# A change to a kernel

A Trainium2 kernel in Tile for eight cores. Each change is traced through the code before it is run; then its result is given, and at the end why.

## The inputs

From the reference program:

~~~python
D_MODEL = 2048
BATCH = 1
SEQ = 256
DEPTH = 2
EPS = 1e-6
D_FF = 4 * D_MODEL
GLA_HEADS = 4
GLA_DK = 128
GLA_DV = 256
GLA_GATE_RANK = 16
GLA_GATE_TAU = 16.0
GLA_CHUNK = 64
MOBA_HEADS = 8
MOBA_HD = 128
MOBA_BLOCK = 256
MOBA_TOPK = 3
MOBA_Q_CHUNK = 16
FOX_HEADS = 8
FOX_HD = 128
FOX_Q_BLOCK = 128
HGRN_HEADS = 8
HGRN_DK = 128
HGRN_DV = 128
HGRN_CHUNK = 64
EVEN_SIZES = (GLA_HEADS * GLA_DK, GLA_HEADS * GLA_DK, GLA_HEADS * GLA_DV, GLA_HEADS * GLA_DV, GLA_GATE_RANK,
              MOBA_HEADS * MOBA_HD, MOBA_HEADS * MOBA_HD, MOBA_HEADS * MOBA_HD)
EVEN_IN = 4 * GLA_HEADS * GLA_DK // 2 + 2 * GLA_HEADS * GLA_DV + GLA_GATE_RANK + 3 * MOBA_HEADS * MOBA_HD
EVEN_MIX = GLA_HEADS * GLA_DV + MOBA_HEADS * MOBA_HD
ODD_SIZES = (FOX_HEADS * FOX_HD, FOX_HEADS * FOX_HD, FOX_HEADS * FOX_HD, FOX_HEADS,
             HGRN_HEADS * HGRN_DK, HGRN_HEADS * HGRN_DK, HGRN_HEADS * HGRN_DV, HGRN_HEADS * HGRN_DV)
N_EVEN = (DEPTH + 1) // 2
N_ODD = DEPTH // 2
def setup_float32(seed: int = 0) -> dict:
    key = jax.random.key(0)
    ks = jax.random.split(key, 24)
    def nrm(k, shape, scale):
        return jax.random.normal(k, shape, F32) * scale
    def gain(k, shape):
        return 1.0 + 0.02 * jax.random.normal(k, shape, F32)
    return {
        "x": nrm(ks[0], (BATCH, SEQ, D_MODEL), 1.0),
        "ev_norm_mix": gain(ks[1], (N_EVEN, D_MODEL)),
        "ev_w_in": nrm(ks[2], (N_EVEN, D_MODEL, EVEN_IN), D_MODEL ** -0.5),
        "ev_gla_gate_w2": nrm(ks[3], (N_EVEN, GLA_GATE_RANK, GLA_HEADS * GLA_DK), GLA_GATE_RANK ** -0.5),
        "ev_gla_gate_b": nrm(ks[4], (N_EVEN, GLA_HEADS * GLA_DK), 0.1),
        "ev_gla_out_norm": gain(ks[5], (N_EVEN, GLA_DV)),
        "ev_w_out": nrm(ks[6], (N_EVEN, EVEN_MIX, D_MODEL), EVEN_MIX ** -0.5),
        "ev_norm_mlp": gain(ks[7], (N_EVEN, D_MODEL)),
        "ev_w_up": nrm(ks[8], (N_EVEN, D_MODEL, D_FF), D_MODEL ** -0.5),
        "ev_w_down": nrm(ks[9], (N_EVEN, D_FF, D_MODEL), D_FF ** -0.5),
        "od_norm_mix": gain(ks[10], (N_ODD, D_MODEL)),
        "od_w_in": nrm(ks[11], (N_ODD, D_MODEL, ODD_IN), D_MODEL ** -0.5),
        "od_fox_fgate_b": nrm(ks[12], (N_ODD, FOX_HEADS), 0.1),
        "od_hgrn_out_norm": gain(ks[13], (N_ODD, HGRN_DV)),
        "od_w_out": nrm(ks[14], (N_ODD, ODD_MIX, D_MODEL), ODD_MIX ** -0.5),
        "od_norm_mlp": gain(ks[15], (N_ODD, D_MODEL)),
        "od_w_up": nrm(ks[16], (N_ODD, D_MODEL, D_FF), D_MODEL ** -0.5),
        "od_w_down": nrm(ks[17], (N_ODD, D_FF, D_MODEL), D_FF ** -0.5),
        "hgrn_lb_raw": nrm(ks[18], (DEPTH, HGRN_HEADS * HGRN_DK), 0.1),
        "final_norm": gain(ks[19], (D_MODEL,)),
    }
def setup_float32(seed=0):
    import zlib
    import numpy as np
    out = dict(_drawn_inputs(seed))
    spreads = {}
    factors = {'ev_norm_mix': 2.694,
     'ev_gla_gate_b': 2.996,
     'ev_gla_out_norm': 6.095,
     'ev_norm_mlp': 3.018,
     'od_norm_mix': 5.65,
     'od_fox_fgate_b': 40.765,
     'od_hgrn_out_norm': 25.285,
     'od_norm_mlp': 15.767,
     'hgrn_lb_raw': 8.0,
     'final_norm': 24.712}
    for name, (base, spread) in spreads.items():
        noise = np.random.default_rng([zlib.crc32(name.encode()), seed]).standard_normal(out[name].shape)
        drawn = base * np.exp(spread * noise) if base else spread * noise
        out[name] = __import__('jax').numpy.asarray(drawn.astype(out[name].dtype))
    for name, factor in factors.items():
        out[name] = (out[name] * factor).astype(out[name].dtype)
    return out
def setup_inputs():
    return {k: jnp.asarray(v).astype(jnp.bfloat16) for k, v in setup_float32(0).items()}
~~~

## The kernel

This version passes the check below. Parts that the changes do not touch are left out, as marked.

~~~python
import numpy as np
import ml_dtypes
from concourse import mybir, bass
import concourse.tile as tile
BF = mybir.dt.bfloat16
F32 = mybir.dt.float32
AF = mybir.ActivationFunctionType
ALU = mybir.AluOpType
AX = mybir.AxisListType
RG = [list(range(8))]
NEG = -1.0e30
SC = 128.0 ** -0.5
def input_shard_spec():
    a = ("core_a", "core_b", "hbm")
    h = ("core_a", "core_b")
    return {
        "ev_gla_gate_w2": (None, None, h),
        "ev_gla_gate_b": (None, h),
        "ev_gla_out_norm": (None, "hbm"),
        "ev_w_out": (None, None, a),
        "ev_norm_mlp": (None, a),
        "ev_w_up": (None, None, a),
# ... lines 23 to 32 left out
def _tables():
    T = 128
    i = np.arange(T)
    s, t = i[:, None], i[None, :]
    W = np.zeros((T, 9, T), np.float32)
    M = np.zeros((T, 8, T), np.float32)
# ... lines 39 to 47 left out
    U = (s <= t).astype(np.float32)
# ... lines 49 to 59 left out
def kernel(tc, ins, outs):
# ... lines 61 to 73 left out
    ):
        K = Kern(tc, nc, ins, out, wp, cp, sp, pp, pid)
        K.consts(identf_d, identb_d, bfc_d, slopes_d)
        K.run()
class Kern:
    def __init__(self, tc, nc, ins, out, wp, cp, sp, pp, pid):
        self.tc, self.nc, self.ins, self.out = tc, nc, ins, out
        self.wp, self.cp, self.sp, self.pp, self.pid = wp, cp, sp, pp, pid
        self.wdmas = []
        self.depth = 3
    def acc(self, name, dt=F32, n=512):
        return self.pp.tile([128, n], dt, name=name, tag="acc", bufs=4)
    def big(self, name):
        return self.pp.tile([128, 512], F32, name=name, tag="big", bufs=2)
    def misc(self, name, dt=F32, n=512):
        return self.pp.tile([128, n], dt, name=name, tag="misc", bufs=2)
    def consts(self, identf_d, identb_d, bfc_d, slopes_d):
        nc, cp, sp, ins = self.nc, self.cp, self.sp, self.ins
        self.x = []
        for h in range(2):
            t = sp.tile([128, 2048], BF, name="xh", tag=f"part{h}")
            self.x.append(t)
        nc.sync.dma_start(out=self.x[0][:], in_=ins["x"][0, 0:128, :])
        self.identb = cp.tile([128, 128], BF, name="identb")
        nc.sync.dma_start(out=self.identb[:], in_=identb_d[:, :])
        g16 = cp.tile([16, 128], BF, name="g16")
        nc.scalar.dma_start(out=g16[:], in_=ins["ev_norm_mix"][0].rearrange("(k p) -> k p", p=128))
        nc.scalar.preload_act_table_set("natural_log_exp_and_others")
        self.identf = cp.tile([128, 128], F32, name="identf")
        nc.scalar.dma_start(out=self.identf[:], in_=identf_d[:, :])
        self.onesf = cp.tile([128, 128], F32, name="onesf")
        nc.vector.memset(self.onesf[:], 1.0)
        self.onesb = cp.tile([128, 128], BF, name="onesb")
        nc.vector.memset(self.onesb[:], 1.0)
        self.eps = cp.tile([128, 1], F32, name="eps")
        nc.vector.memset(self.eps[:], 1e-6)
        self.one = cp.tile([128, 1], F32, name="one")
# ... lines 111 to 114 left out
    def warm(self, n):
        ps = self.big("warm")
        for i in range(n):
            self.nc.tensor.matmul(ps[:, 0:128], lhsT=self.onesb[:], rhs=self.onesb[:], start=True, stop=True)
    def x_gain(self):
        nc, cp = self.nc, self.cp
        pg = self.misc("pg16", BF, 1024)
        nc.tensor.transpose(pg[:, 0:16], self.g16[:], self.identb[0:16, 0:16])
        self.g0 = cp.tile([128, 16], F32, name="g0")
        nc.vector.tensor_copy(self.g0[:], pg[:, 0:16])
    def x_prep(self, half):
        nc, sp = self.nc, self.sp
        x = self.x[half]
        e = sp.tile([128, 8, 258], BF, name="hall", tag=f"hall{half}", bufs=1)
        for i in range(2):
            ps = self.acc("pxt", BF, 1024)
            for k in range(8):
                c = (i * 8 + k) * 128
                nc.tensor.transpose(ps[:, k * 128 : k * 128 + 128], x[:, c : c + 128], self.identb[:])
            n = 4 if i == 0 else 2
            nc.vector.tensor_tensor(
                e[:, 4 * i : 4 * i + n, 0:256].rearrange("p r (j t) -> p r j t", j=2),
                ps[:, 0 : n * 256].rearrange("p (r j t) -> p r j t", r=n, j=2),
                self.g0[:, 8 * i : 8 * i + 2 * n].rearrange("p (r j) -> p r j", j=2).unsqueeze(3).to_broadcast([128, n, 2, 128]),
                ALU.mult,
            )
            for k in range(2 * n, 8):
                nc.scalar.activation(e[:, 4 * i + k // 2, (k % 2) * 128 : (k % 2) * 128 + 128], ps[:, k * 128 : k * 128 + 128], AF.Copy, scale=self.g0[:, 8 * i + k : 8 * i + k + 1])
        sq = sp.tile([128, 2048], BF, name="xsq", tag=f"yall{half}0", bufs=1)
        ss = sp.tile([128, 1], F32, name="ss", tag="ss", bufs=4)
        nc.scalar.activation(sq[:], x[:], AF.Square, accum_out=ss[:])
        self.e[half] = e
        self.ss0[half] = ss
    def h_init(self, half):
        nc, sp = self.nc, self.sp
        hh = sp.tile([128, 2, 128], F32, name="h0", tag=f"h0{half}", bufs=1)
        px = self.misc("px", BF, 1024)
        for j in range(2):
            nc.tensor.transpose(px[:, j * 128 : j * 128 + 128], self.xin[:, half, j * 128 : j * 128 + 128], self.identb[:])
        nc.vector.tensor_copy(hh[:], px[:, 0:256].rearrange("p (a t) -> p a t", a=2))
        self.h[half] = hh
    def loads2(self):
        nc, cp, ins = self.nc, self.cp, self.ins
        self.w2 = cp.tile([17, 128], BF, name="w2")
        nc.gpsimd.dma_start(out=self.w2[0:16, :], in_=ins["ev_gla_gate_w2"][0])
        nc.gpsimd.dma_start(out=self.w2[16:17, :], in_=ins["ev_gla_gate_b"][0:1, :])
        self.gn = cp.tile([128, 2], BF, name="gn")
        nc.gpsimd.dma_start(out=self.gn[:, 0:1], in_=ins["ev_gla_out_norm"][0].rearrange("(p o) -> p o", o=1))
        nc.gpsimd.dma_start(out=self.gn[:, 1:2], in_=ins["od_hgrn_out_norm"][0].rearrange("(p o) -> p o", o=1))
        self.gains = cp.tile([128, 3, 2], BF, name="gains")
        for i, n in enumerate(["ev_norm_mlp", "od_norm_mix", "od_norm_mlp"]):
            nc.gpsimd.dma_start(out=self.gains[:, i, :], in_=ins[n][0].rearrange("(j p) -> p j", p=128))
        self.fb0 = cp.tile([128, 1], BF, name="fb")
        nc.gpsimd.dma_start(out=self.fb0[:], in_=ins["od_fox_fgate_b"][0:1, 0:1].to_broadcast([128, 1]))
        self.lr = cp.tile([128, 2], BF, name="lr")
        nc.gpsimd.dma_start(out=self.lr[:], in_=ins["hgrn_lb_raw"].rearrange("r p -> p r"))
    def small1(self):
        nc, cp = self.nc, self.cp
        self.gnf = cp.tile([128, 2], F32, name="gnf")
        self.after(nc.gpsimd.tensor_copy(self.gnf[:], self.gn[:]))
        self.gsel = cp.tile([128, 2], F32, name="gsel")
        nc.gpsimd.tensor_scalar(self.gsel[:], self.slope[:, 1:3], self.gnf[:, 0:1], None, ALU.mult)
        gf = cp.tile([128, 3, 2], F32, name="gf")
        nc.gpsimd.tensor_copy(gf[:], self.gains[:])
        for i in range(3):
            self.gf.append(gf[:, i, :])
    def small2(self):
        nc, cp = self.nc, self.cp
        self.alibi = cp.tile([128, 256], F32, name="alibi")
        nc.gpsimd.tensor_scalar(self.alibi[:], self.rel, self.slope[:, 0:1], None, ALU.mult)
        nc.gpsimd.tensor_tensor(self.alibi[:], self.alibi[:], self.neg, ALU.add)
    def small3(self):
        nc, cp, ins, lr = self.nc, self.cp, self.ins, self.lr
        self.fb = cp.tile([128, 1], F32, name="fbf")
        self.after(nc.gpsimd.tensor_copy(self.fb[:], self.fb0[:]))
        lf = cp.tile([128, 2], F32, name="lrf")
        self.after(nc.gpsimd.tensor_copy(lf[:], lr[:]))
        mx = cp.tile([128, 1], F32, name="lmx")
        nc.vector.tensor_tensor(mx[:], lf[:, 0:1], lf[:, 1:2], ALU.max)
        d = cp.tile([128, 2], F32, name="ld")
        nc.gpsimd.tensor_scalar(d[:], lf[:], mx[:], None, ALU.subtract)
        le = cp.tile([128, 2], F32, name="le")
        lsum = cp.tile([128, 1], F32, name="lsum")
        nc.scalar.activation(le[:], d[:], AF.Exp, accum_out=lsum[:])
        ll = cp.tile([128, 1], F32, name="lls")
        nc.scalar.activation(ll[:], lsum[:], AF.Ln)
        t = cp.tile([128, 1], F32, name="lt")
        nc.gpsimd.tensor_tensor(t[:], d[:, 1:2], ll[:], ALU.subtract)
        self.lb = cp.tile([128, 1], F32, name="lb")
        nc.scalar.activation(self.lb[:], t[:], AF.Exp)
        self.omlb = cp.tile([128, 1], F32, name="omlb")
        nc.gpsimd.tensor_scalar(self.omlb[:], self.lb[:], -1.0, 1.0, ALU.mult, ALU.add)
    def wdma(self, dst, src):
        i = self.nc.sync.dma_start(out=dst, in_=src)
        if len(self.wdmas) >= 12:
            self.tc.add_manual_dep(i.ins, self.wdmas[-self.depth].ins.name, mybir.DependencyInfo(mybir.DependencyClass.Sync, mybir.DependencyReason.DATA), reason="pace weight loads")
        self.wdmas.append(i)
        return i
    def blk(self, name, wv, off, n, slot, parts=2, dt=BF):
        t = self.wp.tile([128, 16, n], dt, name=name, tag="in" + str(slot))
        per = 16 // parts
        for c in range(parts):
            self.wdma(t[:, c * per : (c + 1) * per, :], wv[:, c * per : (c + 1) * per, bass.ds(off, n)])
        return t
    def load_tables(self, which):
        cp = self.cp
        if which == 0:
            self.Wt = cp.tile([128, 1152], BF, name="tabW")
            self.nc.scalar.dma_start(out=self.Wt[:], in_=self.bfc_d[:, 0:1152])
            self.W = self.Wt[:, :]
        elif which == 1:
            self.Mt = cp.tile([128, 1024], BF, name="tabM")
            self.wdma(self.Mt[:], self.bfc_d[:, 1152:2176])
            self.M = self.Mt[:, :]
        else:
            tb = cp.tile([128, 768], BF, name="tabR")
# ... lines 231 to 234 left out
    def load_even_in(self):
# ... lines 236 to 238 left out
        L = {}
        L["gk"] = self.blk("ev_gk", wv, 512 + h * 128, 128, 0)
        self.nc.sync.dma_start(out=self.x[1][:], in_=self.ins["x"][0, 128:256, :])
        self.slope = self.cp.tile([128, 3], F32, name="slope")
# ... lines 243 to 248 left out
        L["gg"] = self.blk("ev_gg", wv, 2048 + pid * 128, 128, 2)
        L["mk"] = self.blk("ev_mk", wv, 4112 + pid * 128, 128, 3)
        self.load_tables(2)
        self.xin = self.cp.tile([128, 2, 256], BF, name="xin")
        self.wdma(self.xin[:], self.ins["x"][0][:, bass.ds(pid * 256, 256)].rearrange("(h t) f -> t h f", t=128))
        L["mq"] = self.blk("ev_mq", wv, 3088 + pid * 128, 128, 4)
        L["mv"] = self.blk("ev_mv", wv, 5136 + pid * 128, 128, 5)
        return L
    def load_odd_in(self):
        w, pid = self.ins["od_w_in"][0], self.pid
        wv = w.rearrange("(k p) f -> p k f", p=128)
        L = {}
# ... lines 261 to 265 left out
        L["ff"] = self.blk("od_ff", wv, 3072 + pid, 1, "r", 1)
        L["fk"] = self.blk("od_fk", wv, 1024 + pid * 128, 128, 4)
        L["fq"] = self.blk("od_fq", wv, pid * 128, 128, 5)
        L["fv"] = self.blk("od_fv", wv, 2048 + pid * 128, 128, "v")
        return L
    def load_out(self, name, w):
        wv = w.rearrange("(k p) f -> p k f", p=128)
        t = self.wp.tile([128, 16, 256], BF, name=name, tag="wout")
        for c in range(2):
            self.wdma(t[:, 8 * c : 8 * c + 8, :], wv[:, 8 * c : 8 * c + 8, :])
        return t
    def load_up(self, name, w):
        wv = w.rearrange("(k p) f -> p k f", p=128)
        res = []
        for c in range(4):
            t = self.wp.tile([128, 16, 256], BF, name=f"{name}{c}", tag=f"U{c}")
            for d in range(2):
                self.wdma(t[:, 8 * d : 8 * d + 8, :], wv[:, 8 * d : 8 * d + 8, c * 256 : c * 256 + 256])
            res.append(t)
        return res
    def load_dn(self, name, w):
        wv = w.rearrange("(k p) f -> p k f", p=128)
        res = []
        for c in range(4):
            t = self.wp.tile([128, 8, 512], BF, name=f"{name}{c}", tag=f"D{c}")
            for d in range(2):
                self.wdma(t[:, 4 * d : 4 * d + 4, :], wv[:, 4 * d : 4 * d + 4, c * 512 : c * 512 + 512])
            res.append(t)
        return res
    def allgather(self, src, dst, stream):
        tc = self.tc
        with tc.collective(replica_groups=RG, shared_outs=[dst], sems=1, stream=stream) as cc:
            (r,) = cc.sems
            inc = cc.remote_dma_broadcast_einops(dst, src, remote_sem=r, repeat="R p f -> S p R f")
            cc.wait_inc(r, inc, acquire=[dst], expected_ns=None)
    def alltoall(self, src, dst, stream):
        tc = self.tc
        with tc.collective(replica_groups=RG, shared_outs=[dst], sems=1, stream=stream) as cc:
            (r,) = cc.sems
            inc = cc.remote_dma_broadcast_einops(dst, src, remote_sem=r, rearrange="R p S f -> S p R f")
            cc.wait_inc(r, inc, acquire=[dst], expected_ns=None)
    def send_a(self, h, gi, half):
        nc, sp = self.nc, self.sp
        m = sp.tile([128, 258], BF, name="hmsg", tag=f"hmsg{half}", bufs=2)
        sq = sp.tile([128, 2, 128], BF, name="hsq", tag="hsq")
        nc.scalar.activation(sq[:], h[:], AF.Square)
        for j in range(2):
            nc.vector.tensor_scalar(m[:, j * 128 : (j + 1) * 128], h[:, j, :], self.gf[gi][:, j : j + 1], None, ALU.mult)
        self.pm[half] = (m, sq)
    def send_b(self, half):
        nc, sp = self.nc, self.sp
        m, sq = self.pm[half]
        ps = self.misc("hss")
        for j in range(2):
            nc.tensor.matmul(ps[:, j : j + 1], lhsT=sq[:, j, :], rhs=self.onesb[:, 0:1], start=True, stop=True)
        nc.vector.tensor_copy(m[:, 256:258], ps[:, 0:2])
        e = sp.tile([128, 8, 258], BF, name="hall", tag=f"hall{half}", bufs=1)
        self.allgather(m[:], e[:], f"h{half}")
        self.e[half] = e
    def rstd_col(self, e, ss=None):
        nc, sp = self.nc, self.sp
        if ss is None:
            ss = sp.tile([128, 1], F32, name="ss", tag="ss", bufs=4)
            nc.vector.tensor_reduce(ss[:], e[:, :, 256:258], AX.XY, ALU.add)
        l = sp.tile([128, 1], F32, name="lss", tag="lss", bufs=4)
        nc.scalar.activation(l[:], ss[:], AF.Ln, bias=self.eps[:], scale=1.0 / 2048)
        r = sp.tile([128, 1], F32, name="rstd", tag="rstd", bufs=4)
        nc.scalar.activation(r[:], l[:], AF.Exp, scale=-0.5)
        return r
    def bcast(self, col, name):
        nc, sp = self.nc, self.sp
        d = sp.tile([128, 128], F32, name="diag", tag="diag")
        nc.vector.tensor_scalar(d[:], self.identf[:], col[:], None, ALU.mult)
        ps = self.misc("bcps")
        nc.tensor.matmul(ps[:, 0:128], lhsT=self.onesf[:], rhs=d[:], start=True, stop=True)
        b = sp.tile([128, 128], F32, name=name, tag=name, bufs=2)
        nc.scalar.copy(b[:], ps[:, 0:128])
        return b
    def n_k(self, e, k):
        return e[:, k // 2, (k % 2) * 128 : (k % 2) * 128 + 128]
    def mmT(self, w, half):
        ps = self.acc("pT")
        for k in range(16):
            self.nc.tensor.matmul(ps[:, 0:128], lhsT=w[:, k, :], rhs=self.n_k(self.e[half], k), start=k == 0, stop=k == 15)
        return ps
    def mmtok(self, w, n, half):
        ps = self.acc("pk")
        for k in range(16):
            self.nc.tensor.matmul(ps[:, 0:n], lhsT=self.n_k(self.e[half], k), rhs=w[:, k, :], start=k == 0, stop=k == 15)
        return ps
    def evT(self, ps, half, name, dt=BF):
        t = self.sp.tile([128, 128], dt, name=name, tag=f"{name}{half}")
        i = self.nc.vector.tensor_tensor(t[:], ps[:, 0:128], self.rbc[half][:], ALU.mult)
        self.st[half][name] = t[:]
        return i
    def after(self, i):
        self.tc.add_manual_dep(i.ins, self.mark.ins.name, mybir.DependencyInfo(mybir.DependencyClass.Sync, mybir.DependencyReason.DATA), reason="later")
    def projT(self, w, half, name, dt=BF):
        self.evT(self.mmT(w, half), half, name, dt)
    def evtok(self, ps, n, half, name, dt=BF):
        t = self.sp.tile([128, n], dt, name=name, tag=f"{name}{half}")
        self.nc.scalar.activation(t[:], ps[:, 0:n], AF.Copy, scale=self.rcol[half][:])
        self.st[half][name] = t[:]
    def projtok(self, w, n, half, name, dt=BF):
        self.evtok(self.mmtok(w, n, half), n, half, name, dt)
    def la_E(self, half, lg, gscale):
        self.la_L(half, lg)
        self.la_X(half, gscale)
    def la_L(self, half, lg):
        nc, sp = self.nc, self.sp
        hi = sp.tile([128, 128], BF, name="lghi", tag="lghi")
        nc.vector.tensor_copy(hi[:], lg)
        lo = sp.tile([128, 128], BF, name="lglo", tag="lglo")
        nc.vector.tensor_tensor(lo[:], lg, hi[:], ALU.subtract)
        self.st[half]["hl"] = (hi, lo)
    def la_X(self, half, gscale):
        nc, sp = self.nc, self.sp
        hi, lo = self.st[half]["hl"]
        E = sp.tile([128, 8, 128], BF, name="E", tag="E", bufs=2)
        W = self.W
        for b in range(2):
            ps = self.big("psE")
            if b == 0:
                segs = [(0, 512, W[:, 0:512])]
            else:
                lv = 7 if half == 0 else 8
                segs = [(0, 384, W[:, 512:896]), (384, 128, W[:, lv * 128 : lv * 128 + 128])]
            for o, n, w in segs:
                nc.tensor.matmul(ps[:, o : o + n], lhsT=hi[:], rhs=w, start=True, stop=False)
                nc.tensor.matmul(ps[:, o : o + n], lhsT=lo[:], rhs=w, start=False, stop=True)
            nc.scalar.activation(E[:, 4 * b : 4 * b + 4, :], ps[:].rearrange("p (a t) -> p a t", a=4), AF.Exp, scale=gscale)
        self.st[half]["E"] = E
    def la_S(self, half, qT, kT, scale):
        nc, sp, E = self.nc, self.sp, self.st[half]["E"]
        QZ = sp.tile([128, 8, 128], BF, name="QZ", tag="QZ")
        KZ = sp.tile([128, 8, 128], BF, name="KZ", tag="KZ", bufs=2)
        nq, nk = (7, 8) if half == 0 else (8, 7)
        for a, b in ((0, 4), (4, 8)):
            bq, bk = min(b, nq), min(b, nk)
            nc.vector.tensor_tensor(QZ[:, a:bq, :], E[:, a:bq, :], qT.unsqueeze(1).to_broadcast([128, bq - a, 128]), ALU.mult)
            nc.vector.tensor_tensor(KZ[:, a:bk, :], E[:, a:bk, :], kT.unsqueeze(1).to_broadcast([128, bk - a, 128]), ALU.mult)
        P = sp.tile([128, 8, 128], BF, name="P", tag="P", bufs=2)
        for b in range(2):
            ps = self.big("psS")
            for i in range(4):
                l = 4 * b + i
                lhs, rhs = (KZ[:, l, :], QZ[:, l, :]) if l < 7 else (kT, qT)
                nc.tensor.matmul(ps[:, i * 128 : i * 128 + 128], lhsT=lhs, rhs=rhs, start=True, stop=True)
            nc.vector.scalar_tensor_tensor(
                P[:, 4 * b : 4 * b + 4, :].rearrange("p a t -> p (a t)"), ps[:], scale, self.M[:, 512 * b : 512 * b + 512], ALU.mult, ALU.mult
            )
        st = self.st[half]
        st["terms"] = [(half, P[:, i, :]) for i in range(8)]
        st["KZ"], st["QZ"] = KZ, QZ
    def la_C(self, scale):
        nc, sp, st = self.nc, self.sp, self.st[1]
        ps = self.big("psC")
        nc.tensor.matmul(ps[:, 0:128], lhsT=self.st[0]["KZ"][:, 7, :], rhs=st["QZ"][:, 7, :], start=True, stop=True)
        Pc = sp.tile([128, 128], BF, name="Pc", tag="Pc")
        nc.vector.tensor_scalar(Pc[:], ps[:, 0:128], scale, None, ALU.mult)
        st["terms"].append((0, Pc[:]))
    def la_O(self, half, vname, ne):
        nc, sp, st = self.nc, self.sp, self.st[half]
        po = self.misc("po")
        terms = st["terms"]
        for e in range(ne):
            for i, (hv, p) in enumerate(terms):
                nc.tensor.matmul(po[:, e * 128 : e * 128 + 128], lhsT=self.st[hv][vname][:, e * 128 : e * 128 + 128], rhs=p, start=i == 0, stop=i == len(terms) - 1)
        n = ne * 128
        sq = sp.tile([128, n], BF, name="osq", tag="osq")
        nc.scalar.activation(sq[:], po[:, 0:n], AF.Square)
        o = sp.tile([128, n], F32, name="osb", tag=f"osb{half}")
        nc.vector.tensor_copy(o[:], po[:, 0:n])
        st["oq"] = (o, sq)
    def la_N(self, half, ne):
        nc, sp, st = self.nc, self.sp, self.st[half]
        o, sq = st["oq"]
        n = ne * 128
        ps = self.big("oss")
        for e in range(ne):
            nc.tensor.matmul(ps[:, 0:128], lhsT=self.onesb[:], rhs=sq[:, e * 128 : e * 128 + 128], start=e == 0, stop=e == ne - 1)
        l = sp.tile([128, 128], F32, name="ol", tag="ol")
        nc.scalar.activation(l[:], ps[:, 0:128], AF.Ln, bias=self.eps[:], scale=1.0 / n)
        r = sp.tile([128, 128], F32, name="or_", tag=f"or{half}")
        nc.scalar.activation(r[:], l[:], AF.Exp, scale=-0.5)
        if ne == 2:
            t0 = sp.tile([128, 128], F32, name="og0", tag="og0")
            nc.vector.tensor_scalar(t0[:], o[:, 0:128], self.gsel[:, 0:1], None, ALU.mult)
            t1 = sp.tile([128, 128], F32, name="og1", tag="og1")
            nc.vector.scalar_tensor_tensor(t1[:], o[:, 128:256], self.gsel[:, 1:2], t0[:], ALU.mult, ALU.add)
            t2 = sp.tile([128, 128], F32, name="on", tag=f"on{half}")
            nc.vector.tensor_tensor(t2[:], t1[:], r[:], ALU.mult)
        else:
            t2 = sp.tile([128, 128], F32, name="on", tag=f"on{half}")
            nc.vector.scalar_tensor_tensor(t2[:], o[:], self.gnf[:, 1:2], r[:], ALU.mult, ALU.mult)
        st["on"] = t2
    def send_y(self, half, kind, y):
        e = self.sp.tile([128, 8, 128], BF, name="yall", tag=f"yall{half}{kind}", bufs=1)
        self.allgather(y, e[:], f"y{half}{kind}")
        self.st[half][f"y{kind}"] = e
    def ytile(self, half, kind):
        return self.sp.tile([128, 128], BF, name="ymsg", tag=f"ymsg{half}{kind}", bufs=1)
    def sa_S(self, half, q, k, bias, extra):
        nc, sp, st = self.nc, self.sp, self.st[half]
        n = 128 * (half + 1)
        ps = self.misc("psA")
        for s in range(half + 1):
            mm = [(st[q], self.st[s][k])] + [(l, r) for (c, l, r) in extra if c == s]
            for i, (l, r) in enumerate(mm):
                nc.tensor.matmul(ps[:, s * 128 : s * 128 + 128], lhsT=l, rhs=r, start=i == 0, stop=i == len(mm) - 1)
        S = sp.tile([128, 256], F32, name="S", tag="S")
        nc.vector.scalar_tensor_tensor(S[:, 0:n], ps[:, 0:n], SC, bias[:, 256 - n : 256], ALU.mult, ALU.add)
        mx = sp.tile([128, 1], F32, name="mx", tag="mx")
        nc.vector.tensor_reduce(mx[:], S[:, 0:n], AX.X, ALU.max, negate=True)
        Pm = sp.tile([128, 256], BF, name="Pm", tag="Pm")
        sm = sp.tile([128, 1], F32, name="sm", tag="sm")
        nc.scalar.activation(Pm[:, 0:n], S[:, 0:n], AF.Exp, bias=mx[:], accum_out=sm[:])
        rc = sp.tile([128, 1], F32, name="rc", tag="rc")
        nc.vector.reciprocal(rc[:], sm[:])
        Pn = sp.tile([128, 256], BF, name="Pn", tag=f"Pn{half}")
        nc.vector.tensor_scalar(Pn[:, 0:n], Pm[:, 0:n], rc[:], None, ALU.mult)
        st["Pn"] = Pn
    def sa_T(self, half):
        nc, sp, st = self.nc, self.sp, self.st[half]
        n = 128 * (half + 1)
        pt = self.misc("ptr", BF, 1024)
        for s in range(half + 1):
            nc.tensor.transpose(pt[:, s * 128 : s * 128 + 128], st["Pn"][:, s * 128 : s * 128 + 128], self.identb[:])
        PT = sp.tile([128, 256], BF, name="PT", tag=f"PT{half}")
        nc.scalar.copy(PT[:, 0:n], pt[:, 0:n])
        st["PT"] = PT
    def sa_O(self, half, v, kind):
        nc, sp, st = self.nc, self.sp, self.st[half]
        po = self.misc("pav")
        for s in range(half + 1):
            nc.tensor.matmul(po[:, 0:128], lhsT=self.st[s][v], rhs=st["PT"][:, s * 128 : s * 128 + 128], start=s == 0, stop=s == half)
        y = self.ytile(half, kind)
        nc.scalar.copy(y[:], po[:, 0:128])
        self.send_y(half, kind, y[:])
    def sigmoid(self, x, n, name):
        nc, sp = self.nc, self.sp
        e = sp.tile([128, n], F32, name=name + "e", tag="sge")
        nc.scalar.activation(e[:], x, AF.Exp, scale=-1.0)
        l = sp.tile([128, n], F32, name=name + "l", tag="sgl")
        nc.scalar.activation(l[:], e[:], AF.Ln, bias=self.one[:])
        s = sp.tile([128, n], F32, name=name + "s", tag=name + "s")
        nc.scalar.activation(s[:], l[:], AF.Exp, scale=-1.0)
        return s
    def sig(self, x, name):
        c = self.sp.tile([128, 128], F32, name="sgc", tag="sgc")
        self.nc.vector.tensor_scalar(c[:], x, -40.0, None, ALU.max)
        return self.sigmoid(c[:], 128, name)
    def silu(self, x, name, dt=BF):
        s = self.sig(x, name)
        o = self.sp.tile([128, 128], dt, name=name + "o", tag=name + "o")
        self.nc.vector.tensor_tensor(o[:], s[:], x, ALU.mult)
        return o
    def logsig(self, src, shape, name):
        nc, sp = self.nc, self.sp
        a = sp.tile(shape, F32, name=name + "a", tag=name + "a")
        nc.scalar.activation(a[:], src, AF.Abs)
        e = sp.tile(shape, F32, name=name + "e", tag=name + "e")
        nc.scalar.activation(e[:], a[:], AF.Exp, scale=-1.0)
        l = sp.tile(shape, F32, name=name + "l", tag=name + "l")
        nc.scalar.activation(l[:], e[:], AF.Ln, bias=self.one[:])
        g = sp.tile(shape, F32, name=name + "g", tag=name + "g", bufs=2)
        nc.vector.scalar_tensor_tensor(g[:], src, 0.0, l[:], ALU.min, ALU.subtract)
        return g
    def gate(self, half):
        nc, sp, st = self.nc, self.sp, self.st[half]
        pg = self.misc("pglr", BF, 1024)
        nc.tensor.transpose(pg[0:16, 0:128], st["glr"], self.identb[:])
        gl = sp.tile([17, 128], BF, name="glrT", tag="glrT", bufs=2)
        nc.vector.memset(gl[:], 1.0)
        nc.vector.tensor_copy(gl[0:16, :], pg[0:16, 0:128])
        st["glT"] = gl
    def gate2(self, half):
        nc, sp, st = self.nc, self.sp, self.st[half]
        gl = st["glT"]
        pz = self.misc("pz")
        nc.tensor.matmul(pz[:, 0:128], lhsT=gl[:], rhs=self.w2[:], start=True, stop=True)
        st["lg"] = self.logsig(pz[:, 0:128], [128, 128], "gz")
    def gated_y(self, half, sg, kind):
        y = self.ytile(half, kind)
        self.nc.vector.tensor_tensor(y[:], self.st[half]["on"][:], sg, ALU.mult)
        self.send_y(half, kind, y[:])
    def norm_in(self, half, ss=None):
        self.rcol[half] = self.rstd_col(self.e[half], ss)
        self.rbc[half] = self.bcast(self.rcol[half], "rbc")
    def even_mix(self, L, wout, wup):
# ... lines 556 to 568 left out
        self.projtok(L["glr"], 16, 1, "glr")
        self.projT(L["gq"], 0, "gq")
        self.gate(0)
        self.gate(1)
        self.projT(L["gq"], 1, "gq")
        self.gate2(0)
        self.gate2(1)
        self.projtok(L["v"], 256, 0, "v")
        self.la_E(0, st[0]["lg"][:], 1.0 / 16.0)
        self.projtok(L["v"], 256, 1, "v")
        self.small1()
        self.projT(L["gg"], 0, "gg")
        self.la_E(1, st[1]["lg"][:], 1.0 / 16.0)
        self.la_S(0, st[0]["gq"], st[0]["gk"], SC)
        sg0 = self.silu(st[0]["gg"], "sg0", F32)
        self.projT(L["mk"], 0, "mk")
        self.small2()
        self.la_O(0, "v", 2)
        self.projT(L["mq"], 0, "mq")
        self.la_N(0, 2)
        self.gated_y(0, sg0[:], 0)
        self.sa_S(0, "mq", "mk", self.alibi, [])
        self.projtok(L["mv"], 128, 0, "mv")
        self.projT(L["mk"], 1, "mk")
        self.sa_T(0)
        self.projT(L["mq"], 1, "mq")
        self.sa_O(0, "mv", 1)
        self.la_S(1, st[1]["gq"], st[1]["gk"], SC)
        self.h_init(0)
        self.h_init(1)
        self.sa_S(1, "mq", "mk", self.alibi, [])
        self.out_k(0, wout, 0, 0)
        self.projT(L["gg"], 1, "gg")
        sg1 = self.silu(st[1]["gg"], "sg1", F32)
        self.out_k(0, wout, 1, 1)
        self.out_h(0, 1)
        self.projtok(L["mv"], 128, 1, "mv")
        self.send_b(0)
        self.la_C(SC)
        self.sa_T(1)
        self.la_O(1, "v", 2)
        self.sa_O(1, "mv", 1)
        self.la_N(1, 2)
        self.gated_y(1, sg1[:], 0)
        self.up_group(0, wup[0], 0)
        self.up_group(0, wup[1], 1)
        self.out_k(1, wout, 0, 1)
        self.out_k(1, wout, 1, 0)
        self.out_h(1, 1)
        self.up_group(0, wup[2], 2)
        self.send_b(1)
        self.up_group(0, wup[3], 3)
    def hf_chain(self, half):
        nc, sp, st = self.nc, self.sp, self.st[half]
        s = self.sig(st["hf"], "hs")
        f = sp.tile([128, 128], F32, name="ff", tag="ff")
        nc.vector.tensor_scalar(f[:], s[:], self.omlb[:], self.lb[:], ALU.mult, ALU.add)
        k = sp.tile([128, 128], BF, name="hk", tag=f"hk{half}")
        nc.vector.tensor_scalar(k[:], f[:], -1.0, 1.0, ALU.mult, ALU.add)
        lf = sp.tile([128, 128], F32, name="lf", tag=f"lf{half}")
        nc.scalar.activation(lf[:], f[:], AF.Ln)
        st["hk"], st["lf"] = k[:], lf
    def hgrn_T(self, half):
        plt = self.misc("plt")
        self.nc.tensor.transpose(plt[:, 0:128], self.st[half]["lf"][:], self.identf[:])
        self.la_L(half, plt[:, 0:128])
    def hgrn_E(self, half):
        self.la_X(half, 1.0)
    def fox_c(self, half):
        nc, sp, st = self.nc, self.sp, self.st[half]
        fl = sp.tile([128, 1], F32, name="fl", tag="fl")
        nc.scalar.activation(fl[:], st["ff"], AF.Identity, bias=self.fb[:])
        ng = self.logsig(fl[:], [128, 1], "fz")
        ngs = sp.tile([128, 1], F32, name="fngs", tag="fngs")
        nc.vector.tensor_scalar(ngs[:], ng[:], -(128.0 ** 0.5), None, ALU.mult)
        hi = sp.tile([128, 128], BF, name="fhi", tag=f"fhi{half}")
        nc.vector.tensor_scalar(hi[:], self.onesf[:], ngs[:], None, ALU.mult)
        lo = sp.tile([128, 128], BF, name="flo", tag=f"flo{half}")
        nc.vector.scalar_tensor_tensor(lo[:], self.onesf[:], ngs[:], hi[:], ALU.mult, ALU.subtract)
        st["fx"] = (hi, lo)
    def fox_S(self, half):
        ex = []
        for s_ in range(half + 1):
            for p in range(s_ + 1):
                rhs = self.U if p == s_ else self.onesb[:]
                for w in self.st[p]["fx"]:
                    ex.append((s_, w[:], rhs))
        self.sa_S(half, "fq", "fk", self.neg, ex)
    def odd_mix(self, L, wout, wup):
        st = self.st
        p0 = self.mmT(L["hf"], 0)
        p1 = self.mmT(L["hq"], 0)
        self.norm_in(0)
        self.evT(p0, 0, "hf", F32)
        self.hf_chain(0)
        self.evT(p1, 0, "hq", F32)
        hq0 = self.silu(st[0]["hq"], "sq0")
        self.projtok(L["hi"], 128, 0, "hi")
        self.down_red(1, 2)
        self.projT(L["hg"], 0, "hg", F32)
        self.projtok(L["ff"], 1, 0, "ff", F32)
        self.hgrn_T(0)
        self.projT(L["fk"], 0, "fk")
        self.send_b(1)
        self.hgrn_E(0)
        self.fox_c(0)
        hg0 = self.silu(st[0]["hg"], "sg0", F32)
        self.projT(L["fq"], 0, "fq")
        self.projtok(L["fv"], 128, 0, "fv")
        self.la_S(0, hq0[:], st[0]["hk"], 1.0)
        self.fox_S(0)
        p0 = self.mmT(L["hf"], 1)
        self.la_O(0, "hi", 1)
        p1 = self.mmT(L["hq"], 1)
        self.sa_T(0)
        self.norm_in(1)
        self.sa_O(0, "fv", 0)
        self.la_N(0, 1)
        self.gated_y(0, hg0[:], 1)
        self.evT(p0, 1, "hf", F32)
        self.hf_chain(1)
        self.evT(p1, 1, "hq", F32)
        hq1 = self.silu(st[1]["hq"], "sq1")
        self.projtok(L["hi"], 128, 1, "hi")
        self.projT(L["hg"], 1, "hg", F32)
        self.projtok(L["ff"], 1, 1, "ff", F32)
        self.hgrn_T(1)
        self.out_k(0, wout, 0, 0)
        self.projT(L["fk"], 1, "fk")
        self.fox_c(1)
        self.out_k(0, wout, 1, 1)
        self.out_h(0, 3)
        self.hgrn_E(1)
        hg1 = self.silu(st[1]["hg"], "sg1", F32)
        self.projT(L["fq"], 1, "fq")
        self.send_b(0)
        self.la_S(1, hq1[:], st[1]["hk"], 1.0)
        self.projtok(L["fv"], 128, 1, "fv")
        self.la_C(1.0)
        self.la_O(1, "hi", 1)
        self.fox_S(1)
        self.la_N(1, 1)
        self.gated_y(1, hg1[:], 1)
        self.up_group(0, wup[0], 0)
        self.sa_T(1)
        self.up_group(0, wup[1], 1)
        self.sa_O(1, "fv", 0)
        self.up_group(0, wup[2], 2)
        self.up_group(0, wup[3], 3)
    def out_k(self, half, wout, n, kind):
        if n == 0:
            self.po[half] = [self.acc("pout0"), self.acc("pout1")]
        ps = self.po[half]
        e = self.st[half][f"y{kind}"]
        for j in range(2):
            for r in range(8):
                self.nc.tensor.matmul(ps[j][:, 0:128], lhsT=wout[:, kind * 8 + r, j * 128 : j * 128 + 128], rhs=e[:, r, :], start=n == 0 and r == 0, stop=n == 1 and r == 7)
    def out_h(self, half, gi):
        nc, sp = self.nc, self.sp
        h2 = sp.tile([128, 2, 128], F32, name="h2", tag=f"h2{half}", bufs=1)
        for j in range(2):
            self.mark = nc.vector.tensor_tensor(h2[:, j, :], self.po[half][j][:, 0:128], self.h[half][:, j, :], ALU.add)
        self.h[half] = h2
        self.send_a(h2, gi, half)
    def up_group(self, half, w, c):
        nc, sp = self.nc, self.sp
        if c == 0:
            self.a[half] = sp.tile([128, 8, 128], BF, name="act", tag=f"act{half}", bufs=1)
        a = self.a[half]
        ps = self.acc("pup")
        for i in range(2):
            for k in range(16):
                nc.tensor.matmul(ps[:, i * 128 : i * 128 + 128], lhsT=w[:, k, i * 128 : i * 128 + 128], rhs=self.n_k(self.e[half], k), start=k == 0, stop=k == 15)
        r = sp.tile([128, 256], F32, name="rl", tag="rl", bufs=2)
        nc.scalar.activation(r[:], ps[:, 0:256], AF.Relu)
        nc.vector.tensor_tensor(a[:, c * 2 : c * 2 + 2, :].rearrange("p a t -> p (a t)"), r[:], r[:], ALU.mult)
    def part(self, half, c, ps):
        nc, sp = self.nc, self.sp
        if c == 0:
            self.pt[half] = sp.tile([128, 8, 256], BF, name="part", tag=f"part{half}", bufs=1)
        dst = self.pt[half][:, 2 * c : 2 * c + 2, :].rearrange("p a t -> p (a t)")
        if c % 2 == 0:
            nc.scalar.copy(dst, ps[:])
        else:
            nc.vector.tensor_copy(dst, ps[:])
        if c == 3:
            rv = sp.tile([128, 8, 256], BF, name="recv", tag=f"yall{half}0", bufs=1)
            self.alltoall(self.pt[half][:], rv[:], f"d{half}")
            self.rv[half] = rv
    def down_T(self, half, wdn, c):
        ps = self.acc("pdn")
        for i in range(4):
            for k in range(8):
                self.nc.tensor.matmul(ps[:, i * 128 : i * 128 + 128], lhsT=wdn[c][:, k, i * 128 : i * 128 + 128], rhs=self.a[half][:, k, :], start=k == 0, stop=k == 7)
        self.part(half, c, ps)
    def down_prep(self, half):
        nc, sp = self.nc, self.sp
        rcol = self.rstd_col(self.e[half])
        rbc = self.bcast(rcol, "rbc2")
        r2 = sp.tile([128, 128], F32, name="r2", tag=f"r2{half}")
        nc.vector.tensor_tensor(r2[:], rbc[:], rbc[:], ALU.mult)
        self.r2[half] = r2
    def down_red(self, half, gi):
        nc, sp = self.nc, self.sp
        rv = self.rv[half]
        t = sp.tile([128, 2, 128], F32, name="dt", tag="dt")
        tf = t[:].rearrange("p a t -> p (a t)")
        s4 = sp.tile([128, 4, 64], F32, name="red4", tag="QZ")
        nc.gpsimd.tensor_tensor(s4[:], rv[:, 0:4, 192:256], rv[:, 4:8, 192:256], ALU.add)
        s2 = sp.tile([128, 2, 64], F32, name="red2", tag="S")
        nc.gpsimd.tensor_tensor(s2[:], s4[:, 0:2, :], s4[:, 2:4, :], ALU.add)
        nc.gpsimd.tensor_tensor(tf[:, 192:256], s2[:, 0, :], s2[:, 1, :], ALU.add)
        nc.vector.tensor_reduce(tf[:, 0:192], rv[:, :, 0:192].rearrange("p r f -> p f r"), AX.X, ALU.add)
        nc.vector.tensor_tensor(t[:], t[:], self.r2[half][:].unsqueeze(1).to_broadcast([128, 2, 128]), ALU.mult)
        h2 = sp.tile([128, 2, 128], F32, name="h3", tag=f"h0{half}", bufs=1)
        nc.vector.tensor_tensor(h2[:], t[:], self.h[half][:], ALU.add)
        self.h[half] = h2
        self.send_a(h2, gi, half)
    def final_prep(self, half):
        nc, sp = self.nc, self.sp
        ht = sp.tile([128, 256], F32, name="htok", tag=f"osb{half}")
        pth = self.misc("pth")
        for j in range(2):
            nc.tensor.transpose(pth[:, j * 128 : j * 128 + 128], self.h[half][:, j, :], self.identf[:])
        nc.scalar.copy(ht[:], pth[:, 0:256])
        rcol = self.rstd_col(self.e[half])
        r2 = sp.tile([128, 1], F32, name="r2c", tag=f"r2c{half}")
        nc.vector.tensor_tensor(r2[:], rcol[:], rcol[:], ALU.mult)
        self.st[half]["ht"], self.st[half]["r2c"] = ht, r2
    def down_tok(self, half, wdn, p, P):
        nc, sp = self.nc, self.sp
        w = 256 // P
        per = 512 // (2 * w)
        if p == 0:
            self.pt[half] = sp.tile([128, P, 8, w], BF, name="partf", tag=f"part{half}", bufs=1)
            self.rv[half] = sp.tile([128, P, 8, w], BF, name="recvf", tag=f"yall{half}0", bufs=1)
        pt = self.pt[half]
        sc = self.st[half]["r2c"][:]
        for g in range(4 // per):
# ... lines 808 to 818 left out
            dst = pt[:, p, 2 * per * g : 2 * per * (g + 1), :].rearrange("p r f -> p (r f)")
            nc.scalar.activation(dst[:, 0:256], ps[:, 0:256], AF.Copy, scale=sc)
            nc.vector.tensor_scalar(dst[:, 256:512], ps[:, 256:512], sc, None, ALU.mult)
        self.alltoall(pt[:, p], self.rv[half][:, p], f"f{half}{p}")
    def final_red(self, half, p, P):
        nc, sp = self.nc, self.sp
        w = 256 // P
        ps = self.misc("predf")
        for r in range(8):
            nc.tensor.matmul(ps[:, 0:w], lhsT=self.identb[:], rhs=self.rv[half][:, p, r, :], start=r == 0, stop=r == 7)
        hf = sp.tile([128, 128], F32, name="hfin", tag="sgl" if p % 2 else "sge")
        nc.vector.tensor_tensor(hf[:, 0:w], ps[:, 0:w], self.st[half]["ht"][:, p * w : (p + 1) * w], ALU.add)
        m = sp.tile([128, w + 2], BF, name="fmsg", tag=f"hmsg{half}", bufs=2)
        nc.gpsimd.memset(m[:, w : w + 2], 0.0)
        sq = sp.tile([128, 128], BF, name="fsq", tag="osq")
        fs = sp.tile([128, 1], F32, name="fss", tag="fss", bufs=2)
        nc.scalar.activation(sq[:, 0:w], hf[:, 0:w], AF.Square, accum_out=fs[:])
        nc.vector.tensor_tensor(m[:, 0:w], hf[:, 0:w], self.fgain[:, p * w : (p + 1) * w], ALU.mult)
        nc.scalar.copy(m[:, w : w + 1], fs[:])
        if p == 0:
            self.msg[half] = sp.tile([128, P, 8, w + 2], BF, name="hallf", tag=f"hall{half}", bufs=1)
        self.allgather(m[:], self.msg[half][:, p], f"g{half}{p}")
    def final_stat(self, half, p, P):
        nc, sp = self.nc, self.sp
        w = 256 // P
        ss = sp.tile([128, 1], F32, name="ssf", tag=f"ssf{half}", bufs=2)
        nc.vector.tensor_reduce(ss[:], self.msg[half][:, p, :, w : w + 2], AX.XY, ALU.add)
        if p < P - 1:
            b = sp.tile([128, 1], F32, name="ssg", tag=f"ssg{half}", bufs=2)
            nc.vector.tensor_scalar(b[:], ss[:], 1.0 / 2048, self.eps[:] if p == 0 else self.fst[half][:], ALU.mult, ALU.add)
            ss = b
        else:
            self.fb_[half] = self.fst[half]
        self.fst[half] = ss
    def final_out(self, half, P):
        nc, sp = self.nc, self.sp
        w = 256 // P
        l = sp.tile([128, 1], F32, name="lss", tag="lss", bufs=4)
        nc.scalar.activation(l[:], self.fst[half][:], AF.Ln, bias=self.fb_[half][:], scale=1.0 / 2048)
        rf = sp.tile([128, 1], F32, name="rstd", tag="rstd", bufs=4)
        nc.scalar.activation(rf[:], l[:], AF.Exp, scale=-0.5)
        ob = sp.tile([128, 8, 256], BF, name="ob", tag=f"part{half}", bufs=1)
        src = self.msg[half][:, :, :, 0:w].rearrange("p c r w -> p r c w")
        dst = ob[:].rearrange("p r (c w) -> p r c w", c=P)
        nc.scalar.activation(dst[:, 6:8], src[:, 6:8], AF.Copy, scale=rf[:])
        for q in range(2):
            r = slice(4 * q, 6 if q else 4)
            nc.vector.tensor_scalar(dst[:, r], src[:, r], rf[:], None, ALU.mult)
            r = slice(4 * q, 4 * q + 4)
            eng = nc.sync if q == 0 else nc.scalar
            eng.dma_start(out=self.out[0, half * 128 : half * 128 + 128, 1024 * q : 1024 * q + 1024], in_=ob[:, r, :].rearrange("p r f -> p (r f)"))
    def run(self):
        nc, cp, ins = self.nc, self.cp, self.ins
        self.h, self.e, self.a, self.pt, self.rv = {}, {}, {}, {}, {}
        self.rcol, self.rbc, self.ss0, self.r2, self.pm, self.po = {}, {}, {}, {}, {}, {}
        self.msg, self.fst, self.fb_ = {}, {}, {}
        self.st = [{}, {}]
        Lin = self.load_even_in()
        self.loads2()
        wout = self.load_out("ev_out", ins["ev_w_out"][0])
        self.depth = 2
        wup = self.load_up("ev_up", ins["ev_w_up"][0])
        self.depth = 3
        wdn = self.load_dn("ev_dn", ins["ev_w_down"][0])
        with self.tc.manual_schedule(engines={mybir.EngineType.PE}):
            self.even_mix(Lin, wout, wup)
        with self.tc.manual_schedule(engines={mybir.EngineType.PE, mybir.EngineType.DVE, mybir.EngineType.Activation}):
            self.down_prep(0)
            self.up_group(1, wup[0], 0)
            self.down_prep(1)
            self.up_group(1, wup[1], 1)
            for c in range(4):
                self.down_T(0, wdn, c)
            self.small3()
            self.up_group(1, wup[2], 2)
            self.up_group(1, wup[3], 3)
            self.down_red(0, 2)
            self.down_T(1, wdn, 0)
            self.down_T(1, wdn, 1)
            self.send_b(0)
            self.down_T(1, wdn, 2)
            self.down_T(1, wdn, 3)
        with self.tc.manual_schedule(engines={mybir.EngineType.PE}):
            Lin = self.load_odd_in()
            wout = self.load_out("od_out", ins["od_w_out"][0])
            wup = self.load_up("od_up", ins["od_w_up"][0])
            self.depth = 3
            wdn = self.load_dn("od_dn", ins["od_w_down"][0])
            self.fgain = cp.tile([128, 256], BF, name="fg")
            nc.sync.dma_start(out=self.fgain[:], in_=ins["final_norm"][:].unsqueeze(0).to_broadcast([128, 256]))
            self.st = [{}, {}]
            self.odd_mix(Lin, wout, wup)
        with self.tc.manual_schedule(engines={mybir.EngineType.PE, mybir.EngineType.DVE, mybir.EngineType.Activation}):
            self.final_prep(0)
            self.out_k(1, wout, 0, 1)
            self.out_k(1, wout, 1, 0)
            self.out_h(1, 3)
            self.down_tok(0, wdn, 0, 2)
            self.send_b(1)
            self.down_tok(0, wdn, 1, 2)
            self.up_group(1, wup[0], 0)
            self.final_red(0, 0, 2)
            self.up_group(1, wup[1], 1)
            self.final_prep(1)
            self.up_group(1, wup[2], 2)
            self.up_group(1, wup[3], 3)
            self.final_red(0, 1, 2)
            self.final_stat(0, 0, 2)
            self.down_tok(1, wdn, 0, 4)
            self.down_tok(1, wdn, 1, 4)
            self.final_stat(0, 1, 2)
            self.final_out(0, 2)
            self.down_tok(1, wdn, 2, 4)
            self.final_red(1, 0, 4)
            self.down_tok(1, wdn, 3, 4)
            self.final_red(1, 1, 4)
            self.final_red(1, 2, 4)
            self.final_stat(1, 0, 4)
            self.final_stat(1, 1, 4)
            self.final_red(1, 3, 4)
            self.final_stat(1, 2, 4)
            self.final_stat(1, 3, 4)
            self.final_out(1, 4)
~~~

## The check

Each version is built for the chip and then run in the instruction-level simulator with its race detector on. The run must end, and the outputs must be finite and agree with the reference within bounds. A version can fail by a data race, a semaphore race, a deadlock, NaN or inf, wrong values, a read of memory that it has not written, or a refusal by the build. The simulator fills memory that was never written with NaN and refuses most reads of bytes that still belong to an earlier tile. Tile gives a tile its slot at its first write; tiles of one tag take their slots in the order in which the code first writes them, while other ready work may be reordered; a deadlock over slots is found when the kernel is built.

## Change 1, to the kernel above

~~~diff
--- before.py
+++ after.py
@@ -151,7 +151,7 @@
         px = self.misc("px", BF, 1024)
         for j in range(2):
             nc.tensor.transpose(px[:, j * 128 : j * 128 + 128], self.xin[:, half, j * 128 : j * 128 + 128], self.identb[:])
-        nc.vector.tensor_copy(hh[:], px[:, 0:256].rearrange("p (a t) -> p a t", a=2))
+        nc.scalar.copy(hh[:], px[:, 0:256].rearrange("p (a t) -> p a t", a=2))
         self.h[half] = hh
     def loads2(self):
         nc, cp, ins = self.nc, self.cp, self.ins
@@ -434,8 +434,13 @@
         n = ne * 128
         sq = sp.tile([128, n], BF, name="osq", tag="osq")
         nc.scalar.activation(sq[:], po[:, 0:n], AF.Square)
-        o = sp.tile([128, n], F32, name="osb", tag=f"osb{half}")
-        nc.vector.tensor_copy(o[:], po[:, 0:n])
+        o = sp.tile([128, 128], F32, name="osb", tag=f"og{half}")
+        if ne == 2:
+            t0 = sp.tile([128, 128], F32, name="og0", tag="og0")
+            nc.scalar.activation(t0[:], po[:, 0:128], AF.Copy, scale=self.gsel[:, 0:1])
+            nc.vector.scalar_tensor_tensor(o[:], po[:, 128:256], self.gsel[:, 1:2], t0[:], ALU.mult, ALU.add)
+        else:
+            nc.scalar.activation(o[:], po[:, 0:128], AF.Copy, scale=self.gnf[:, 1:2])
         st["oq"] = (o, sq)
     def la_N(self, half, ne):
         nc, sp, st = self.nc, self.sp, self.st[half]
@@ -448,16 +453,8 @@
         nc.scalar.activation(l[:], ps[:, 0:128], AF.Ln, bias=self.eps[:], scale=1.0 / n)
         r = sp.tile([128, 128], F32, name="or_", tag=f"or{half}")
         nc.scalar.activation(r[:], l[:], AF.Exp, scale=-0.5)
-        if ne == 2:
-            t0 = sp.tile([128, 128], F32, name="og0", tag="og0")
-            nc.vector.tensor_scalar(t0[:], o[:, 0:128], self.gsel[:, 0:1], None, ALU.mult)
-            t1 = sp.tile([128, 128], F32, name="og1", tag="og1")
-            nc.vector.scalar_tensor_tensor(t1[:], o[:, 128:256], self.gsel[:, 1:2], t0[:], ALU.mult, ALU.add)
-            t2 = sp.tile([128, 128], F32, name="on", tag=f"on{half}")
-            nc.vector.tensor_tensor(t2[:], t1[:], r[:], ALU.mult)
-        else:
-            t2 = sp.tile([128, 128], F32, name="on", tag=f"on{half}")
-            nc.vector.scalar_tensor_tensor(t2[:], o[:], self.gnf[:, 1:2], r[:], ALU.mult, ALU.mult)
+        t2 = sp.tile([128, 128], F32, name="on", tag=f"on{half}")
+        nc.vector.tensor_tensor(t2[:], o[:], r[:], ALU.mult)
         st["on"] = t2
     def send_y(self, half, kind, y):
         e = self.sp.tile([128, 8, 128], BF, name="yall", tag=f"yall{half}{kind}", bufs=1)
@@ -596,9 +593,9 @@
         self.la_S(1, st[1]["gq"], st[1]["gk"], SC)
         self.h_init(0)
         self.h_init(1)
-        self.sa_S(1, "mq", "mk", self.alibi, [])
         self.out_k(0, wout, 0, 0)
         self.projT(L["gg"], 1, "gg")
+        self.sa_S(1, "mq", "mk", self.alibi, [])
         sg1 = self.silu(st[1]["gg"], "sg1", F32)
         self.out_k(0, wout, 1, 1)
         self.out_h(0, 1)
@@ -667,8 +664,8 @@
         self.down_red(1, 2)
         self.projT(L["hg"], 0, "hg", F32)
         self.projtok(L["ff"], 1, 0, "ff", F32)
+        self.projT(L["fk"], 0, "fk")
         self.hgrn_T(0)
-        self.projT(L["fk"], 0, "fk")
         self.send_b(1)
         self.hgrn_E(0)
         self.fox_c(0)
@@ -692,13 +689,13 @@
         self.projtok(L["hi"], 128, 1, "hi")
         self.projT(L["hg"], 1, "hg", F32)
         self.projtok(L["ff"], 1, 1, "ff", F32)
+        self.projT(L["fk"], 1, "fk")
         self.hgrn_T(1)
         self.out_k(0, wout, 0, 0)
-        self.projT(L["fk"], 1, "fk")
+        self.hgrn_E(1)
         self.fox_c(1)
         self.out_k(0, wout, 1, 1)
         self.out_h(0, 3)
-        self.hgrn_E(1)
         hg1 = self.silu(st[1]["hg"], "sg1", F32)
         self.projT(L["fq"], 1, "fq")
         self.send_b(0)
@@ -884,18 +881,18 @@
             self.even_mix(Lin, wout, wup)
         with self.tc.manual_schedule(engines={mybir.EngineType.PE, mybir.EngineType.DVE, mybir.EngineType.Activation}):
             self.down_prep(0)
-            self.up_group(1, wup[0], 0)
-            self.down_prep(1)
-            self.up_group(1, wup[1], 1)
             for c in range(4):
                 self.down_T(0, wdn, c)
             self.small3()
+            self.up_group(1, wup[0], 0)
+            self.up_group(1, wup[1], 1)
+            self.down_prep(1)
             self.up_group(1, wup[2], 2)
+            self.down_red(0, 2)
             self.up_group(1, wup[3], 3)
-            self.down_red(0, 2)
+            self.send_b(0)
             self.down_T(1, wdn, 0)
             self.down_T(1, wdn, 1)
-            self.send_b(0)
             self.down_T(1, wdn, 2)
             self.down_T(1, wdn, 3)
         with self.tc.manual_schedule(engines={mybir.EngineType.PE}):
@@ -934,8 +931,8 @@
             self.final_red(1, 1, 4)
             self.final_red(1, 2, 4)
             self.final_stat(1, 0, 4)
+            self.final_red(1, 3, 4)
             self.final_stat(1, 1, 4)
-            self.final_red(1, 3, 4)
             self.final_stat(1, 2, 4)
             self.final_stat(1, 3, 4)
             self.final_out(1, 4)
~~~

### Trace

1. The hunks, in order.
- `h_init`: the evacuation of `px` (PSUM, tag misc, BF16) into `hh` (tag `h0{half}`, F32) moves from VectorE to ScalarE.
- `la_O`: `o` shrinks from [128, n] in tag `osb{half}` to [128, 128] in tag `og{half}`. A tile `t0` in tag `og0` now lives here, and gains are applied while reading `po`.
- `la_N`: the gain code goes; one `tensor_tensor` makes `t2` (tag `on{half}`) from `o` and `r`.
- `even_mix`: `sa_S(1, ...)` moves behind `out_k(0, wout, 0, 0)` and `projT(L["gg"], 1, "gg")`; tags acc, misc, S.
- `odd_mix`, half 0: `projT` of `fk` goes before `hgrn_T(0)`. Half 1: the same, and `hgrn_E(1)` moves up before `fox_c(1)`; tags acc, misc, big, E.
- `run`, middle block: `down_T(0, ...)` and `small3` go before `up_group(1, ...)`; `down_prep(1)` goes later, `down_red(0, 2)` and `send_b(0)` earlier.
- `run`, tail: `final_red(1, 3, 4)` goes before `final_stat(1, 1, 4)`.

2. `h_init`: is `nc.scalar.copy(hh[:], px[:, 0:256]...)` legal? The Trainium skill's PSUM page lets ScalarE read PSUM at any dtype. The output is F32 in SBUF, 2 x 128 elements against 256. Both transposes write `px` first, and Tile makes the semaphores. That closes it.

3. `la_O`, operands. For `ne == 2`, `nc.scalar.activation(t0[:], po[:, 0:128], AF.Copy, scale=self.gsel[:, 0:1])` takes a [128, 1] F32 scale from SBUF. `gsel` is written by `small1()`, which `even_mix` calls before `la_O(0, "v", 2)`. The VectorE instruction reads `po[:, 128:256]` from PSUM and `t0` from SBUF, so only one tensor input is in PSUM. For `ne == 1` the scale is `self.gnf[:, 1:2]`, also from `small1`. All are legal and written.

4. `la_O`, arithmetic. Before: (o0·gsel0 + o1·gsel1)·r. Now `o` holds o0·gsel0 + o1·gsel1, and `la_N` multiplies by `r`. The odd layer had o·gnf·r, and has (o·gnf)·r now. `sq` still squares the raw `po[:, 0:n]`. The values are equal apart from rounding.

5. `la_O`, slots. Which tag does `o` get? `tag=f"og{half}"` at half 0 is the string `"og0"`. The scratch tile is `t0 = sp.tile([128, 128], F32, name="og0", tag="og0")`. At half 0 the two tiles share a tag. Neither gives `bufs`, so the number of slots is the default of `sp`, whose creation is in the left-out lines of `kernel`.

6. What do the printed lines say about that default? Where two tiles of one tag are live together, the code asks for it: `tag=name, bufs=2` for `rbc` of both halves, `bufs=2` for `g` in `logsig` (both halves are made before `la_E` reads them), `bufs=2` for `glrT`, E, KZ. Elsewhere halves are kept apart by the tag name (`f"{name}{half}"`, `f"osb{half}"`). The tag `part{half}` is first used without `bufs` for `xh`, then with `bufs=1` by `part`, `partf` and `ob`. These all fit a default of one. The default itself is not printed, so some doubt stays.

7. Run half 0 of the even layer with one slot in `og0`. `la_O(0, "v", 2)` calls `tile()` for `o` first, but a slot is given at the first write.
- First write of the tag: the ScalarE `activation` into `t0`. It takes the slot.
- Next first write: `nc.vector.scalar_tensor_tensor(o[:], po[:, 128:256], self.gsel[:, 1:2], t0[:], ALU.mult, ALU.add)`. Its output `o` needs a slot of `og0`.
- The slot is free only after `t0` is released, and that release depends on all accessors of `t0`. The last accessor is this same instruction, which reads `t0[:]`.
So the instruction waits for a release that waits for the instruction. No other reordering of ready work changes this, since `t0` must be written before it is read.

8. Could the other calls get round it? Half 1: `o` is in `og1` and `t0` in `og0`, so there is no such cycle there. The odd layer makes no `t0`. The old code had `o` in `osb{half}` and `t1` in `og1`, with `t0` alone in `og0`, so no instruction read and first-wrote one tag. Only `la_O(0, "v", 2)` closes the loop, and every build traces it.

9. Would two slots close it? Then `t0` and `o` would hold one each, `la_N(0, 2)` would read `o`, and half 1's `t0` would follow. So the outcome turns on step 6.

10. `even_mix` order. `out_k(0, wout, 0, 0)` opens two acc tiles that stay until `out_h(0, 1)`; `projT` of `gg` takes a third of four and is drained by `evT`. `sa_S(1, ...)` uses misc only, and its `mq`, `mk` of half 1 are projected earlier. The move leaves room.

11. `odd_mix`. `hgrn_T(1)` writes `lghi` and `lglo` after `hgrn_E(0)` has read half 0's. `hgrn_E(1)` reads `st[1]["hl"]`, set in `hgrn_T(1)` before it. E has two buffers and E of half 0 is consumed in `la_S(0, ...)`. Nothing waits backwards.

12. Middle block, with PE, DVE and Activation in program order. `down_T(0, wdn, c)` reads `a[0]`, finished by `up_group(0, wup[3], 3)`. Its weights are loaded ahead of the odd layer's loads. `down_red(0, 2)` needs `r2[0]` from `down_prep(0)` and `rv[0]` from the exchange at `c == 3`; both lie before it. `send_b(0)` reads `pm[0]` from that `down_red`, and rewrites tag `hall0`, whose readers `up_group(0, ...)` and `down_prep(0)` are behind. `down_prep(1)` runs before `down_red(1, 2)`. Every producer stands in front of its reader.

13. Tail. `final_red(1, 3, 4)` uses the fourth message of `hmsg1` with two buffers; the earlier sends do not wait for any `final_stat`. `ssf` is still written in the order p = 0, 1, 2, 3, and `ssg` in the order p = 0, 1, 2. This closes.

14. Weighing. Steps 2 to 4 and 10 to 13 find nothing. Step 7 is a cycle over one slot, certain on every schedule if the tag has one slot, as the printed tags indicate. The forecast is a deadlock over the tag `og0`, found when the kernel is built, at `la_O(0, "v", 2)`.

Verdict before the run: it deadlocks (chance of passing: 8 in 100).

### Result

The version deadlocked.

~~~text
concourse.bass_interp.DeadlockException: Deadlock detected!
Tile recv_1285 (needed by I-1287, InstRemoteDMABroadcastHostgenTriggerAnt from kernel.py::303) is waiting for a slot of tag 'yall00' of pool 'sp' (bufs=1); all of that tag's slots are held by yall_639.
Tile hall_1089 (needed by I-1091, InstRemoteDMABroadcastHostgenTriggerAnt from kernel.py::297) is waiting for a slot of tag 'hall1' of pool 'sp' (bufs=1); all of that tag's slots are held by hall_267.
Tile osb_605 (needed by I-608, InstTensorScalarPtr from kernel.py::441) is waiting for a slot of tag 'og0' of pool 'sp' (bufs=1); all of that tag's slots are held by og0_606.
Tile od_hi_1645 (needed by I-1646, InstDMACopy from kernel.py::208) is waiting for a slot of tag 'in2' of pool 'wp' (bufs=1); all of that tag's slots are held by ev_gg_144.
If the tiles on a line above must be live at the same time, raise bufs= for their tag or give some of them another tag.
Core 0, ins I-636, InstTensorTensor from kernel.py::457 deadlocked waiting for instruction I-608, InstTensorScalarPtr from kernel.py::441 to complete in instruction I-636
Core 0, ins I-638, InstTensorTensor from kernel.py::547 deadlocked waiting for instruction I-636, InstTensorTensor from kernel.py::457 to complete in instruction I-638
Core 0, ins I-643, InstRemoteDMABroadcastHostgenTriggerAnt from kernel.py::299 deadlocked waiting for instruction I-638, InstTensorTensor from kernel.py::547 to complete in instruction I-643
Core 0, ins I-644, InstRemoteWaitInc from kernel.py::300 deadlocked waiting for instruction I-643, InstRemoteDMABroadcastHostgenTriggerAnt from kernel.py::299 to complete in instruction I-644
Core 0, ins I-760, InstMatmult from kernel.py::722 deadlocked waiting for instruction I-644, InstRemoteWaitInc from kernel.py::300 to complete in instruction I-760
Core 0, ins I-761, InstMatmult from kernel.py::722 deadlocked waiting for instruction I-644, InstRemoteWaitInc from kernel.py::300 to complete in instruction I-761
[cut]
~~~

## Trying a fix

Step 7 found this fault: I-608, line 441, needs a slot for osb_605 in tag `og0` (bufs=1), and og0_606, which it reads, holds it. The changed `tag=f"og{half}"` set it off. The repair must separate the tags; `osb{half}` already exists for `htok`. The printed message is cut.

~~~diff
--- before.py
+++ after.py
@@ -435,5 +435,5 @@
         sq = sp.tile([128, n], BF, name="osq", tag="osq")
         nc.scalar.activation(sq[:], po[:, 0:n], AF.Square)
-        o = sp.tile([128, 128], F32, name="osb", tag=f"og{half}")
+        o = sp.tile([128, 128], F32, name="osb", tag=f"osb{half}")
         if ne == 2:
             t0 = sp.tile([128, 128], F32, name="og0", tag="og0")
~~~

The slot of `og0` now serves only `t0`, while `o` takes `osb0` or `osb1` and is released after `la_N`, well before `htok` needs that tag. Space falls, since `og1` disappears and `htok` already sizes `osb{half}`. The remaining risk is a fault that the build-time deadlock hid, in the reordered middle block or in `hgrn_E(1)`, but steps 10 to 13 find every producer ahead of its reader. A pass is likely. Chance of passing: 86 in 100.

The patched version passed the check.

The pass confirms that parting the two tags cures the fault, and the reorderings of steps 10 to 13 ran with it in place; no hunk was tested alone, and the patched version was not run on a chip. The patch gives up nothing of the change except the new tag name. The code shows another place to mend: a tag of its own for `t0`, whose effect no run tested. The try's sentence that the repair must separate the tags is too strong: the message also offers a larger `bufs=`, and with two slots in `og0` the tiles `t0` and `o` would hold one each; no run tested that either.

## Why change 1 failed

The rule is that of the builder's slot allocation: a tile gets its slot at its first write, and the slot is freed only after every accessor of the tile before it. In a tag with one slot, an instruction that reads one tile and is the first write of another can therefore never start. Before the change `o` had tag `osb{half}` and `t1` had `og1`, so at half 0 `t0` was alone in `og0`.

On a chip. The build stops while the instructions are being ordered, so no program exists and nothing reaches a chip.

The trace in hindsight. The forecast was right, by the real cause. Step 5 found the string clash, step 7 the instruction that waits for its own release, and step 8 limited it to half 0 of the even layer.

Step 6 inferred the default of one slot from how other tags are written, since the creation of `sp` lies in left-out lines; the message's `bufs=1` settles that, and with it the doubt in step 9. Steps 10 to 13 closed the reorderings; the patched version keeps them and passes, which agrees for the simulator.

To carry over. When a tile's tag is built from an f-string, expand it for every value and compare it with the literal tags nearby; in a one-slot tag, an instruction that reads one tile and first-writes another can never get its slot.
